# A change to a kernel

A Trainium2 kernel in raw Bass. Each change is traced through the code before it is run; then its result is given, and at the end why.

## The inputs

From the reference program:

~~~python
D_MODEL = 1024
BATCH = 1
SEQ = 512
DEPTH = 2
CHUNK = 64
D_MIX = D_MODEL
N_Q_HEADS = 8
N_KV_HEADS = 2
HEAD_DIM = 64
D_ATTN = N_Q_HEADS * HEAD_DIM
D_KV = N_KV_HEADS * HEAD_DIM
WINDOW = 128
WINDOW_CHUNKS = WINDOW // CHUNK
D_CONV = D_MIX // 4
CONV_WIDTH = 31
D_SC = D_MIX // 4
SC_WIDTH = 3
N_IN = D_ATTN + 2 * D_KV + 2 * D_CONV + 3 * D_SC
D_FF = 2816
RMS_EPS = 1e-6
LN_EPS = 1e-5
NEG_INF = -1e30
kernel_name = "hybrid_conformer_shortconv_swa_sink_encoder"
_drawn_inputs = setup_inputs
def setup_inputs(seed: int = 0) -> dict:
    key = jax.random.key(seed)
    ks = jax.random.split(key, 16)
    nrm = jax.random.normal
    f32 = jnp.float32
    x = nrm(ks[0], (BATCH, SEQ, D_MODEL), f32)
    g_norm = 1.0 + 0.02 * nrm(ks[1], (DEPTH, 3, D_MODEL), f32)
    w_ff_gate = nrm(ks[2], (DEPTH, 2, D_MODEL, D_FF), f32) * D_MODEL ** -0.5
    w_ff_up = nrm(ks[3], (DEPTH, 2, D_MODEL, D_FF), f32) * D_MODEL ** -0.5
    w_ff_down = nrm(ks[4], (DEPTH, 2, D_FF, D_MODEL), f32) * D_FF ** -0.5
    w_in = nrm(ks[5], (DEPTH, D_MODEL, N_IN), f32) * D_MODEL ** -0.5
    w_dw31 = nrm(ks[6], (DEPTH, CONV_WIDTH, D_CONV), f32) * CONV_WIDTH ** -0.5
    b_dw31 = 0.02 * nrm(ks[7], (DEPTH, D_CONV), f32)
    g_ln_conv = 1.0 + 0.02 * nrm(ks[8], (DEPTH, D_CONV), f32)
    b_ln_conv = 0.02 * nrm(ks[9], (DEPTH, D_CONV), f32)
    w_sc3 = nrm(ks[10], (DEPTH, SC_WIDTH, D_SC), f32) * SC_WIDTH ** -0.5
    sinks = 0.5 * nrm(ks[11], (DEPTH, N_Q_HEADS), f32)
    g_grp = 1.0 + 0.02 * nrm(ks[12], (DEPTH, D_MIX), f32)
    w_out = nrm(ks[13], (DEPTH, D_MIX, D_MODEL), f32) * D_MIX ** -0.5
    g_final = 1.0 + 0.02 * nrm(ks[14], (D_MODEL,), f32)
    return {"x": x, "g_norm": g_norm, "w_ff_gate": w_ff_gate, "w_ff_up": w_ff_up,
            "w_ff_down": w_ff_down, "w_in": w_in, "w_dw31": w_dw31, "b_dw31": b_dw31,
            "g_ln_conv": g_ln_conv, "b_ln_conv": b_ln_conv, "w_sc3": w_sc3, "sinks": sinks,
            "g_grp": g_grp, "w_out": w_out, "g_final": g_final}
def setup_inputs(seed=0):
    import zlib
    import numpy as np
    out = dict(_drawn_inputs(seed))
    spreads = {}
    factors = {'g_ln_conv': 4.74, 'b_ln_conv': 4.794, 'sinks': 8.0, 'g_grp': 2.827, 'g_final': 2.886}
    for name, (base, spread) in spreads.items():
        noise = np.random.default_rng([zlib.crc32(name.encode()), seed]).standard_normal(out[name].shape)
        drawn = base * np.exp(spread * noise) if base else spread * noise
        out[name] = __import__('jax').numpy.asarray(drawn.astype(out[name].dtype))
    for name, factor in factors.items():
        out[name] = (out[name] * factor).astype(out[name].dtype)
    return out
~~~

## The kernel

This version passes the check below. Parts that the changes do not touch are left out, as marked.

~~~python
from contextlib import ExitStack
import concourse.bass as bass
from concourse import mybir
F32 = mybir.dt.float32
F32R = mybir.dt.float32r
ALU = mybir.AluOpType
ACT = mybir.ActivationFunctionType
AX = mybir.AxisListType
P = 128
RMS_EPS = 1e-6
LN_EPS = 1e-5
CHUNK = 64
HEADS, KV_HEADS, HEAD_DIM = 8, 2, 64
RAW = 2
RING = 4
def encoder_trunk(nc, x_in, g_norm, w_gate, w_up, w_down, w_in, w_dw31, b_dw31, g_ln, b_ln, w_sc3,
                  sinks, g_grp, w_out, g_final, out):
    _, T, D = x_in.shape
    L, _, _, FF = w_gate.shape
    N_IN = w_in.shape[2]
    KD = D // P
    FT = FF // P
    HALF = FT // 2
    NT = T // P
    UT = N_IN // P
    TAPS = w_dw31.shape[1]
    SC_TAPS = w_sc3.shape[1]
    D_ATTN = HEADS * HEAD_DIM
    D_CONV = w_dw31.shape[2]
    CT = D_CONV // P
    assert (KD, NT, UT, CT) == (8, 4, 16, 2) and T == 512 and FT % 2 == 0 and D_ATTN == 4 * P
    CA, CG, UK, UV, UQ = [0, 2], [1, 3], 4, 5, 6
    SC, SX, SB = [10, 13], [11, 14], [12, 15]
    TWO_BANKS = 10
    COL = D_ATTN + 2 * KV_HEADS * HEAD_DIM
    COLS = ([COL, COL + 2 * P, COL + P, COL + 3 * P, D_ATTN, D_ATTN + P] + [None] * 4
            + [COL + (4 + i) * P for i in (2, 4, 0, 3, 5, 1)])
    GATE_UP, DOWN, W_IN, W_OUT = 0, 2 * FT, 2 * FT + 2 * KD, 2 * FT + 2 * KD + UT
    FFN = [0, W_OUT + KD]
    UNITS = FFN[1] + 2 * FT + 2 * KD
    PROJ = [0, 2 * FT, 2 * FT + UT]
    PROJS = PROJ[2] + 2 * FT
    RES = [0, KD, 2 * KD]
    RESES = 3 * KD
    NORM_FFN0, NORM_MIX, NORM_ATTN, NORM_FFN1 = range(4)
    NORMS = 4
    RSTDS = 3
# ... lines 48 to 55 stand in the diff
    C_GLN = C_BDW + L * CT
    C_BLN = C_GLN + L * CT
    C_SC3 = C_BLN + L * CT
    N_PAR = C_SC3 + L * SC_TAPS * CT
    N_DW = L * TAPS * CT
    assert N_PAR <= P and N_DW <= P and UNITS % RING == 0
    with ExitStack() as ctx:
        def sb(name, shape, dt=F32):
            return ctx.enter_context(nc.sbuf_tensor(name, shape, dt))
        def sem(name):
            return ctx.enter_context(nc.semaphore(name))
        x = sb("x", [P, KD, T])
        xh = sb("xh", [P, KD, T], F32R)
        xl = sb("xl", [P, KD, T], F32R)
# ... lines 70 to 72 left out
        sq = sb("sq", [P, 2, T])
        acc = sb("acc", [P, T])
        rstd = sb("rstd", [P, T])
# ... lines 76 to 78 left out
        par = sb("par", [P, N_PAR])
        dw = sb("dw", [P, N_DW])
# ... lines 81 to 110 left out
        xnat = at("xnat", [P, NT, D])
# ... lines 112 to 118 left out
        RES_BANK, STAT, SCORES, PROBS_T, HEADS_OUT = 4, 6, 2, 4, 7
        raw_landed = [sem(f"raw_landed{i}") for i in range(RAW)]
        in_landed = [sem(f"in_landed{i}") for i in range(NT)]
# ... lines 122 to 146 left out
        in_t = sem("in_t")
        sinks_ready = sem("sinks_ready")
        sig_ready = sem("sig_ready")
# ... lines 150 to 156 stand in the diff
        silu_conv = sem("silu_conv")
        sc_ready = sem("sc_ready")
        sqb_ready = sem("sqb_ready")
# ... lines 160 to 166 left out
        NORM_O = (stat_ready, root_ready, inv_ready, diag_ready, spread_ready, rstd, 0, HEADS_OUT)
# ... lines 168 to 187 left out
        block = ctx.enter_context(nc.Block())
        def apart(eng):
            eng.sem_inc(passed, 1)
# ... lines 191 to 194 left out
        out_attn_v = w_out[:, 0:D_ATTN, :].rearrange("l (h j p) c -> l h p j c", h=2, j=4)
        out_conv_v = w_out[:, D_ATTN:D, :].rearrange("l (g k p) c -> l g p k c", p=P, g=2)
        CONV_G, SC_G, ATTN_G = range(3)
        WO = [(SC_G, 0, 4), (ATTN_G, 0, 2), (ATTN_G, 2, 2), (ATTN_G, 4, 2), (CONV_G, 0, 4),
              (SC_G, 4, 4), (CONV_G, 4, 4), (ATTN_G, 6, 2)]
        UNITS_OF = [[i for i in range(KD) if WO[i][1] <= d < WO[i][1] + WO[i][2]] for d in range(KD)]
        COMPLETE = [[d for d in range(KD) if UNITS_OF[d][-1] == i] for i in range(KD)]
        GROUP_TILES = [[4, 5], [6, 7], [0, 1, 2, 3]]
# ... lines 203 to 208 stand in the diff
                for dst, src in parts:
                    sp.dma_start(dst, src).then_inc(raw_landed[s], 16)
            def ffn(l, j):
                with sp.Fori(0, FT) as f:
                    n = l * UNITS + FFN[j] + 2 * f
                    for s, v in enumerate((gate_v, up_v)):
                        load(n + s, s, [(raw[:, s, 0:KD, :], v[l, j, :, :, bass.ds(f * P, P)])])
                with sp.Fori(0, KD) as d:
                    n = l * UNITS + FFN[j] + DOWN + 2 * d
                    for s in range(2):
                        load(n + s, s, [(raw[:, s, :, :], down_v[l, j, s, :, :, bass.ds(d * P, P)])])
            with sp.Fori(0, L) as l:
                ffn(l, 0)
                for i in range(UT):
# ... lines 223 to 226 left out
                    else:
                        j = i - UQ
# ... lines 229 to 242 left out
            for t in range(NT):
                for h in range(2):
                    sp.wait_ge(y_read[h], t + 1)
                sp.dma_start(out[0, t * P:(t + 1) * P, :], ynat[:, t, :]).then_inc(out_landed, 16)
            sp.wait_ge(out_landed, 16 * NT)
# ... lines 248 to 257 left out
        def _(pool):
# ... lines 259 to 263 left out
            def sum_squares(read, first, count=KD):
                for i in range(count):
                    pool.wait_ge(sq_ready, first + i + 1)
# ... lines 267 to 271 left out
                    else:
                        pool.wait_ge(acc_ready, first + i)
# ... lines 274 to 276 left out
            with nc.gpsimd.Fori(0, L) as l:
                r, n = KD + l * RESES, l * NORMS
# ... lines 279 to 281 left out
                nc.gpsimd.memset(z[:, :, 0:TAPS - 1], 0.0)
                nc.gpsimd.memset(cx[:, :, 0:SC_TAPS - 1], 0.0)
                nc.gpsimd.memset(probs[:, :, 0:2, CHUNK:P], 0.0).then_inc(pads_zero, 1)
                for p in range(PAIRS):
# ... lines 286 to 288 left out
                    for j in range(1, 4):
                        if j > 1:
                            pool.wait_ge(sqa_sum, l * 3 * PAIRS + 3 * p + j - 1)
                        nc.gpsimd.tensor_tensor(to, sqa[:, 0] if j == 1 else to, sqa[:, j], ALU.add)\
                            .then_inc(sqa_sum, 1)
                sum_squares(n + NORM_MIX + 1, r + RES[1])
# ... lines 295 to 302 stand in the diff
                     (parnat[C_BDW:C_GLN, :], b_dw31.rearrange("l (c p) -> (l c) p", p=P)),
                     (parnat[C_GLN:C_BLN, :], g_ln.rearrange("l (c p) -> (l c) p", p=P)),
                     (parnat[C_BLN:C_SC3, :], b_ln.rearrange("l (c p) -> (l c) p", p=P)),
# ... lines 306 to 308 left out
            for l in range(L):
# ... lines 310 to 313 left out
                loads.append((parnat[c + 4:c + KD, :], grp[l, D_ATTN:D].rearrange("(k p) -> k p", p=P)))
            for dst, src in loads:
                act.dma_start(dst, src).then_inc(par_landed, 16)
            assert len(loads) == PAR_LOADS
            def split(l, n, tiles):
                n, s, landed = n
                act.wait_ge(raw_landed[s % 2], landed)
                act.wait_ge(unit_done, l * UNITS + n + 1)
                nc.scalar.copy(wh[:, s % RING, 0:tiles, :], raw[:, s % RAW, 0:tiles, :]).then_inc(hi_ready, 1)
            def unit(l, n):
                return n, n, l * PER_SLOT[n % 2] + 16 * (n // 2 + 1) + extra(n)
            def loop_unit(l, n0, i, k):
                return n0 + 4 * i + k, k, l * PER_SLOT[k % 2] + 16 * (n0 // 2 + k // 2 + 1) + extra(n0 + k) + 32 * i
            def scaled_x(count, d, column):
                cnt, first = count
                act.wait_ge(x_ready, cnt + 1)
                nc.scalar.activation(xh[:, d, :], x[:, d, :], ACT.Copy, scale=column).then_inc(xh_ready, 1)
# ... lines 331 to 337 left out
            def root(stream, n, features, eps=RMS_EPS):
                stat_s, root_s, _, _, _, _, k, b = stream
                act.wait_ge(stat_s, n + 1)
                nc.scalar.activation(small[:, k, 0, :], bank[b][:, 0:NT], ACT.Sqrt, bias=eps,
                                     scale=1.0 / features).then_inc(root_s, 1)
            def rsqrt_diagonal(stream, n):
                _, _, inv_s, diag_s, _, to, k, _ = stream
                act.wait_ge(inv_s, n + 1)
                for t in range(NT):
                    d = nc.scalar.activation(to[:, t * P:(t + 1) * P], ident[:, :], ACT.Copy,
                                             scale=small[:, k, 1, t:t + 1])
# ... lines 349 to 360 left out
            nc.scalar.copy(dw[:, :], bank[STAT][:, P:P + N_DW]).then_inc(const_ready, 1)
# ... lines 362 to 364 left out
            def ffn(l, j, last_tiles, last_ahead):
# ... lines 366 to 385 left out
                def residual(d, after):
# ... lines 387 to 391 left out
                    xd = x[:, bass.ds(d, 1), :].rearrange("p a t -> p (a t)")
                    xhd = xh[:, bass.ds(d, 1), :].rearrange("p a t -> p (a t)")
                    nc.scalar.activation(xhd, xd, ACT.Copy, scale=par[:, bass.ds(c, 1)]).then_inc(xh_ready, 1)
                    return s, xd
                with nc.scalar.Fori(0, KD // 2 - 1) as i:
                    for h in range(2):
                        s, xd = residual(2 * i + h, None)
                        squares((s, h, False), xd)
                        for k in range(2):
                            split(l, loop_unit(l, base + DOWN + 4, i, 2 * h + k), HALF)
                for h in range(2):
                    s, xd = residual(KD - 2 + h, None)
                    squares((s, h, False), xd)
                    for n in last_ahead[h]:
                        split(l, unit(l, n), last_tiles)
            with nc.scalar.Fori(0, L) as l:
                for n in range(4):
                    split(l, unit(l, n), KD)
# ... lines 410 to 425 stand in the diff
                    act.wait_ge(max_ready, l * PAIRS + p + 1)
                    if p:
                        act.wait_ge(probsT_ready, 2 * (l * PAIRS + p))
                    for kv in range(2):
                        for g in range(4):
                            keys = CHUNK if p == 0 and g < 2 else P
                            i = 4 * kv + g
                            nc.scalar.activation(probs[:, kv, g, 0:keys], bank[SCORES + kv][:, g * P:g * P + keys],
                                                 ACT.Exp, bias=soft[:, S_NEG, p, i:i + 1], scale=HEAD_DIM ** -0.5,
                                                 accum_out=soft[:, S_SUM, p, i:i + 1])
                    nc.scalar.activation(soft[:, S_ES, p, :], soft[:, S_SINK, p, :], ACT.Exp).then_inc(exp_ready, 1)
                def normalise(p):
                    act.wait_ge(den_ready, l * PAIRS + p + 1)
                    for i in range(8):
                        pr = probs[:, i // 4, i % 4, :]
                        t = nc.scalar.activation(pr, pr, ACT.Copy, scale=soft[:, S_R, p, i:i + 1])
                    t.then_inc(probs_ready, 1)
                def copy_probsT(p):
                    for kv in range(2):
                        act.wait_ge(probsT_ready, 2 * (l * PAIRS + p) + kv + 1)
                        if p:
                            act.wait_ge(o_ready, l * PAIRS + p)
                        nc.scalar.copy(probsT[:, kv, :, :].rearrange("p g q -> p (g q)"), bank[PROBS_T + kv][:, :])\
                            .then_inc(probsT_read, 1)
# ... lines 450 to 461 left out
                def root_b(norm, eps=RMS_EPS):
                    root(NORM_B, l * NORMS_B + norm, D_CONV, eps)
                def diagonal_b(norm):
                    rsqrt_diagonal(NORM_B, l * NORMS_B + norm)
                def read_heads(p):
                    act.wait_ge(o_ready, l * PAIRS + p + 1)
                    nc.scalar.copy(uq[:, 2 * p:2 * p + 2, :, :].rearrange("p c j q -> p (c j q)"),
                                   bank[HEADS_OUT][:, :]).then_inc(o_read, 1)
                    heads_squares(p)
                def high_y(tiles, y0, ready0):
                    for i, t in enumerate(tiles):
                        act.wait_ge(y_ready, l * KD + ready0 + i + 1)
                        nc.scalar.copy(chunked(yh[:, y0 + i, :], t), tile(t)).then_inc(yh_ready, 1)
                for b in range(2):
                    act.wait_ge(v_t, 2 * l + b + 1)
# ... lines 477 to 516 stand in the diff
                    apart(act)
                    nc.scalar.activation(u[:, CA[c], :], u[:, CA[c], :], ACT.Silu,
                                         bias=par[:, bass.ds(l * CT + C_BLN + c, 1)],
                                         scale=par[:, bass.ds(l * CT + C_GLN + c, 1)]).then_inc(silu_conv, 1)
                for c in range(CT):
                    act.wait_ge(silu_conv, l * CT + c + 1)
                    squares_b(NORM_CONV, c, u[:, CA[c], :])
                root_b(NORM_CONV)
                diagonal_b(NORM_CONV)
                high_y(CA, 4, Y_FIRST[CONV_G])
                for i in range(KD):
                    for d in COMPLETE[i]:
# ... lines 529 to 531 left out
                        nc.scalar.activation(xh[:, d, :], x[:, d, :], ACT.Copy,
                                             scale=par[:, bass.ds(l * 3 * KD + C_NORM + 2 * KD + d, 1)])\
# ... lines 534 to 542 left out
            for t in range(NT):
                act.wait_ge(y_t, 2 * t + 1)
                if t == 0:
                    act.wait_ge(inv_ready, L * NORMS + 1)
# ... lines 547 to 549 left out
        def _(dve):
            dve.sem_inc(lo_ready, RAW)
            dve.sem_inc(proj_read, 4)
            def split(l, n, s, tiles):
                dve.wait_ge(hi_ready, l * UNITS + n + 1)
                nc.vector.tensor_tensor(wl[:, s % RING, 0:tiles, :], raw[:, s % RAW, 0:tiles, :],
                                        wh[:, s % RING, 0:tiles, :].bitcast(F32), ALU.subtract)\
                    .then_inc(lo_ready, 1)
            def low_x(cnt, d, column):
# ... lines 559 to 561 left out
                nc.vector.scalar_tensor_tensor(out=ld, in0=xd, scalar=column, in1=hd.bitcast(F32),
                                               op0=ALU.mult, op1=ALU.subtract).then_inc(xl_ready, 1)
# ... lines 564 to 579 left out
            def ffn(l, j, last_tiles, last_ahead):
                base = FFN[j]
                def hidden(f, ahead):
# ... lines 583 to 587 left out
                    nc.vector.tensor_tensor(gate[:, :], bank[b][:, :], rstd[:, :], ALU.mult).then_inc(gate_ready, 1)
# ... lines 589 to 591 left out
                    nc.vector.tensor_tensor(prod[:, :], bank[b + 1][:, :], rstd[:, :], ALU.mult).then_inc(proj_read, 2)
# ... lines 593 to 596 left out
                    nc.vector.tensor_tensor(prod[:, :], gate[:, :], prod[:, :], ALU.mult).then_inc(prod_ready, 1)
# ... lines 598 to 610 left out
                def residual(d, h):
                    r = l * RESES + RES[2 * j] + d
                    dve.wait_ge(unit_done, l * UNITS + base + DOWN + 2 * d + RING + 2)
                    xd = x[:, bass.ds(d, 1), :].rearrange("p a t -> p (a t)")
                    nc.vector.scalar_tensor_tensor(out=xd, in0=bank[RES_BANK + h][:, :], scalar=0.5, in1=xd,
                                                   op0=ALU.mult, op1=ALU.add).then_inc(x_ready, 1)
                    low_x(KD + r, d, par[:, bass.ds(l * 3 * KD + C_NORM + (2 * j + 1) * KD + d, 1)])
                with nc.vector.Fori(0, KD // 2 - 1) as i:
                    for h in range(2):
                        residual(2 * i + h, h)
                        for k in range(2):
                            split(l, 4 * i + base + DOWN + 4 + 2 * h + k, 2 * h + k, HALF)
                for h in range(2):
# ... lines 624 to 630 stand in the diff
                ffn(l, 0, KD, [(W_IN, W_IN + 1), (W_IN + 2, W_IN + 3)])
                inverse(NORM_A, l * NORMS + NORM_MIX)
                dve.wait_ge(rstd_ready, l * RSTDS + 2)
# ... lines 634 to 639 left out
                def take(i):
                    dve.wait_ge(unit_done, l * UNITS + W_IN + i + 1 + RING)
                    b = i % 4 if i < TWO_BANKS else i % 2
                    if UQ <= i < UQ + 4:
                        nc.vector.tensor_tensor(uq[:, :, i - UQ, :], chunked(bank[b][:, :], i), chunked(rstd[:, :], i),
                                                ALU.mult).then_inc(proj_read, 1)
                    else:
                        nc.vector.tensor_tensor(u[:, i, :], bank[b][:, :], rstd[:, :], ALU.mult).then_inc(proj_read, 1)
                def taken(i):
                    dve.wait_ge(proj_read, l * PROJS + PROJ[1] + i + 1 + 4)
                def chunked(ap, t):
                    return ap.rearrange("p (n q) -> p n q", q=CHUNK) if UQ <= t < UQ + 4 else ap
# ... lines 652 to 673 stand in the diff
                        sc = bank[SCORES + kv][:, :].rearrange("p (g k) -> p g k", k=P)
                        if p == 0:
                            nc.vector.reduce_max(soft[:, S_MAX, p, 4 * kv:4 * kv + 2], sc[:, 0:2, 0:CHUNK], axis=AX.X)
# ... lines 677 to 680 left out
                    sk = sink[:, bass.ds(l * KV_HEADS * 4, KV_HEADS * 4)]
                    steps_done()
                    step(nc.vector.scalar_tensor_tensor(out=soft[:, S_M, p, :], in0=soft[:, S_MAX, p, :],
                                                        scalar=HEAD_DIM ** -0.5, in1=sk, op0=ALU.mult, op1=ALU.max))
                    steps_done()
                    nc.vector.tensor_scalar(soft[:, S_NEG, p, :], soft[:, S_M, p, :], -1.0, None, ALU.mult)
                    nc.vector.tensor_tensor(soft[:, S_SINK, p, :], sk, soft[:, S_M, p, :], ALU.subtract)\
                        .then_inc(max_ready, 1)
                def invert_sums(p):
                    dve.wait_ge(exp_ready, l * PAIRS + p + 1)
                    step(nc.vector.tensor_tensor(soft[:, S_DEN, p, :], soft[:, S_SUM, p, :], soft[:, S_ES, p, :],
                                                 ALU.add))
                    steps_done()
                    nc.vector.reciprocal(soft[:, S_R, p, :], soft[:, S_DEN, p, :]).then_inc(den_ready, 1)
                def scale_y(tiles, y0, stream, n):
                    dve.wait_ge(stream[4], n + 1)
                    apart(dve)
                    for i, t in enumerate(tiles):
                        nc.vector.scalar_tensor_tensor(out=tile(t), in0=tile(t),
                                                       scalar=par[:, bass.ds(l * KD + C_GRP + y0 + i, 1)],
                                                       in1=chunked(bank[stream[7]][:, :], t), op0=ALU.mult,
                                                       op1=ALU.mult).then_inc(y_ready, 1)
                def low_y(tiles, y0, ready0):
                    for i, t in enumerate(tiles):
                        dve.wait_ge(yh_ready, l * KD + ready0 + i + 1)
                        nc.vector.tensor_tensor(chunked(yl[:, y0 + i, :], t), tile(t),
                                                chunked(yh[:, y0 + i, :].bitcast(F32), t), ALU.subtract)\
                            .then_inc(yl_ready, 1)
                def short_conv(c):
                    a, b = SC[c], SB[c]
                    step(nc.vector.tensor_tensor(cx[:, c, SC_TAPS - 1:SC_TAPS - 1 + T], u[:, a, :], u[:, SX[c], :],
                                                 ALU.mult))
                    for t in range(SC_TAPS):
                        steps_done()
                        w = par[:, bass.ds(l * SC_TAPS * CT + C_SC3 + CT * t + c, 1)]
                        if t == 0:
                            step(nc.vector.tensor_scalar(u[:, a, :], cx[:, c, 0:T], w, None, ALU.mult))
                        else:
                            step(nc.vector.scalar_tensor_tensor(out=u[:, a, :], in0=cx[:, c, t:t + T], scalar=w,
                                                                in1=u[:, a, :], op0=ALU.mult, op1=ALU.add))
# ... lines 721 to 784 stand in the diff
                        .then_inc(ln_ready, 1)
                inverse(NORM_B, l * NORMS_B + NORM_CONV)
                scale_y(CA, 4, NORM_B, l * NORMS_B + NORM_CONV)
                low_y(CA, 4, Y_FIRST[CONV_G])
                assert own[0] == VEC_STEPS
                for i in range(KD):
                    if COMPLETE[i]:
                        dve.wait_ge(unit_done, l * UNITS + W_OUT + i + 1 + RING)
                        for d in COMPLETE[i]:
                            nc.vector.tensor_tensor(x[:, d, :], bank[d][:, :], x[:, d, :], ALU.add).then_inc(x_ready, 1)
                        for d in COMPLETE[i]:
                            low_x(KD + l * RESES + RES[1] + d, d,
                                  par[:, bass.ds(l * 3 * KD + C_NORM + 2 * KD + d, 1)])
                    split(l, W_OUT + 4 + i, i % 4, KD)
                ffn(l, 1, None, [(), ()])
            for d in range(KD):
                c = C_NORM + 3 * L * KD + d
                nc.vector.tensor_scalar(yT[:, d, :], x[:, d, :], par[:, c:c + 1], None, ALU.mult).then_inc(y_scaled, 1)
            inverse(NORM_A, L * NORMS)
            dve.wait_ge(inv_ready, L * NORMS + 1)
            for t in range(NT):
                dve.wait_ge(y_t, 2 * t + 2)
                nc.vector.tensor_scalar(ynat[:, t, T:2 * T], bank[2 * (t % 2) + 1][:, :], small[:, 0, 1, t:t + 1], None,
                                        ALU.mult).then_inc(y_read[1], 1)
        @block.tensor
        def _(pe):
            pe.sem_inc(unit_done, RING)
# ... lines 812 to 815 left out
            for d in range(KD):
                if d >= 2:
                    pe.wait_ge(x_ready, d - 1)
                for t in range(NT):
                    if d == 0:
                        pe.wait_ge(in_landed[t], 16)
                    mm = nc.tensor.transpose(bank[RES_BANK + d % 2][:, t * P:(t + 1) * P],
                                             xnat[:, t, d * P:(d + 1) * P], ident[:, :])
                mm.then_inc(in_t, 1)
            def tile_product(o, s, k, ah, al, first, last):
# ... lines 826 to 837 stand in the diff
                    for i, tile in enumerate(tiles):
                        mm = nc.tensor.matmul(bank[stream[7]][:, t:t + 1], tile[:, t * P:(t + 1) * P], ones[:, 0:1],
                                              start=i == 0, stop=i == len(tiles) - 1)
# ... lines 841 to 844 left out
            def spread(stream, n):
                _, _, _, diag_s, spread_s, src, _, b = stream
                pe.wait_ge(diag_s, n + 1)
                nc.tensor.matmul(bank[b][:, :], ones[:, :], src[:, :], start=True, stop=True).then_inc(spread_s, 1)
            def project_pair(l, n, q, h, done, between):
                for k in range(2):
                    projection(l, n + k, 2 * h + k, 2 * h + k, l * PROJS + q + k + 1, done)
                    if k == 0:
                        between()
            def pair(l, n, q, h, done):
                for k in range(2):
                    projection(l, n + k, 2 * h + k, 2 * h + k, l * PROJS + q + k + 1, done)
            def ffn(l, j):
                base, q0 = FFN[j], PROJ[2 * j]
                done = l * RESES + (0, 2 * KD)[j]
                project_pair(l, base, q0, 0, done, lambda: stat(done + KD))
                spread(NORM_A, l * NORMS + (NORM_FFN0, NORM_FFN1)[j])
                pair(l, base + 2, q0 + 2, 1, done)
                with nc.tensor.Fori(1, FT // 2) as i:
                    for h in range(2):
                        pair(l, 4 * i + base + 2 * h, 4 * i + q0 + 2 * h, h, done)
# ... lines 866 to 877 left out
                                                  f == 0, f == FT - 1)
                            mm.then_inc(unit_done, 1)
# ... lines 880 to 888 stand in the diff
                def spread_b(norm):
                    spread(NORM_B, l * NORMS_B + norm)
                def scores(p):
                    if p:
                        pe.wait_ge(exp_ready, l * PAIRS + p)
                    for kv in range(2):
                        rows = slice(64 * kv, 64 * kv + 64)
                        for c in range(2):
                            n = 2 * p + c
                            k0 = max(0, (n - 1) * CHUNK)
                            keys = (n + 1) * CHUNK - k0
                            for pr in range(2):
                                g = (2 * c + pr) * P
                                mm = nc.tensor.matmul(
                                    bank[SCORES + kv][:, g:g + keys],
                                    uq[rows, n, 2 * pr:2 * pr + 2, :].rearrange("p j q -> p (j q)"),
                                    u[rows, UK, k0:k0 + keys], start=True, stop=True)
                    mm.then_inc(scores_ready, 1)
                def transpose_probs(p):
                    pe.wait_ge(probs_ready, l * PAIRS + p + 1)
                    if p:
                        pe.wait_ge(probsT_read, 2 * (l * PAIRS + p))
                    else:
                        pe.wait_ge(v_ready, 2 * l + 2)
                    for kv in range(2):
                        for g in range(4):
                            mm = nc.tensor.transpose(bank[PROBS_T + kv][:, g * P:(g + 1) * P], probs[:, kv, g, :],
                                                     ident[:, :])
                        mm.then_inc(probsT_ready, 1)
                def heads(p):
                    if p:
                        pe.wait_ge(o_read, l * PAIRS + p)
                    for kv in range(2):
                        pe.wait_ge(probsT_read, 2 * (l * PAIRS + p) + kv + 1)
                        apart(pe)
                        for c in range(2):
                            n = 2 * p + c
                            K = CHUNK if n == 0 else P
                            mm = nc.tensor.matmul(bank[HEADS_OUT][64 * kv:64 * kv + 64, c * 256:(c + 1) * 256],
                                                  vtok[0:K, n, 64 * kv:64 * kv + 64],
                                                  probsT[0:K, kv, 2 * c:2 * c + 2, :], start=True, stop=True)
                    mm.then_inc(o_ready, 1)
                def project_y(i, between={}):
                    g, d0, n = WO[i]
                    tiles = GROUP_TILES[g]
                    pe.wait_ge(lo_ready, l * UNITS + W_OUT + i + 1 + RAW)
                    for dd in range(n):
                        for k, y in enumerate(tiles):
                            pe.wait_ge(yl_ready, l * KD + Y_FIRST[g] + k + 1)
                            mm = tile_product(bank[d0 + dd][:, :], i % RING, k * n + dd, yh[:, y, :], yl[:, y, :],
                                              i == UNITS_OF[d0 + dd][0] and k == 0,
                                              i == UNITS_OF[d0 + dd][-1] and k == len(tiles) - 1)
                        if dd in between:
                            between[dd]()
                    mm.then_inc(unit_done, 1)
                take_in(0)
                stat(done + KD)
                take_in(1)
                spread(NORM_A, l * NORMS + NORM_MIX)
                for i in range(2, 11):
                    take_in(i)
                pe.wait_ge(proj_read, l * PROJS + PROJ[1] + 10 + 4)
                for b in range(2):
                    for i in range(4):
                        t0 = max(0, (4 * b + i - 1) * CHUNK)
                        mm = nc.tensor.transpose(bank[PROBS_T + b][:, i * P:(i + 1) * P], u[:, UV, t0:t0 + P],
                                                 ident[:, :])
# ... lines 956 to 985 stand in the diff
                                              stop=c == CT - 1)
                    mm.then_inc(mean_ready, 1)
                def stat_ln():
                    pe.wait_ge(ln_ready, l * 2 * CT + CT)
                    stat_b(NORM_LN)
                def stat_conv():
                    pe.wait_ge(ln_ready, (l + 1) * 2 * CT)
# ... lines 993 to 1003 stand in the diff
            def tokens(t):
                for h in range(2):
# ... lines 1006 to 1013 left out
            pe.wait_ge(acc_ready, L * RESES + KD)
            sum_features(NORM_A, [acc])
# ... lines 1016 to 1022 stand in the diff
def kernel(**inputs):
    import numpy as _np
# ... lines 1025 to 1038 left out
~~~

## The check

Each version is built for the chip and then run in the instruction-level simulator with its race detector on. The run must end, and the outputs must be finite and agree with the reference within bounds. A version can fail by a data race, a semaphore race, a deadlock, NaN or inf, wrong values, a read of memory that it has not written, or a refusal by the build. The simulator fills memory that was never written with NaN and refuses most reads of bytes that still belong to an earlier tile. The race detector takes semaphore waits and drains, with what follows from them, as order. Queue order serves between TensorE's matmuls and transposes, except in the row-tile case below; on another engine it does not order a compute instruction's write after an earlier compute instruction's read, whatever the distance. It also counts as data races, when nothing orders them, two engines on one PSUM bank and 32-partition quadrant, reads included; two matmuls from different row tiles of one tiling mode into one bank and quadrant; and two Pool instructions in which different Q7 cores both read or both write the same 16 partitions, the cores being counted from each operand's start partition. A wait on an engine's compute instruction covers its earlier compute instructions. Most reads of SBUF or PSUM bytes last written under another tensor's name are refused, padding included.

## Change 1, to the kernel above

~~~diff
--- before.py
+++ after.py
@@ -48,8 +48,9 @@
     NORM_SC, NORM_LN, NORM_CONV = range(3)
     NORMS_B = 3
     PAIRS = T // (2 * CHUNK)
-    TAP_BLOCKS = [2, 3, 2, 3, 2, 3, 2, 2, 1, 2, 1, 1, 2, 1, 3]
-    assert sum(TAP_BLOCKS) == TAPS - 1
+    TAP_BLOCKS = [(0, 4, 0), (0, 4, 0)] + [(n, 0, 0) for n in (2, 3, 2, 3, 2, 3, 1, 1, 1, 2, 1, 1)] \
+        + [(0, 0, n) for n in (2, 4, 2)]
+    assert all(sum(b[0] + b[1 + c] for b in TAP_BLOCKS) == TAPS - 1 for c in range(CT))
     C_NORM = 0
     C_GRP = C_NORM + 3 * L * KD + KD
     C_BDW = C_GRP + L * KD
@@ -150,7 +151,7 @@
         pads_zero = sem("pads_zero")
         gated = sem("gated")
         first_tap = sem("first_tap")
-        conv_step = sem("conv_step")
+        conv_step = [sem(f"conv_step{c}") for c in range(CT)]
         vec_step = sem("vec_step")
         mean_ready = sem("mean_ready")
         ln_ready = sem("ln_ready")
@@ -203,6 +204,8 @@
         Y_FIRST = [6, 0, 2]
         @block.sync
         def _(sp):
+            for t in range(NT):
+                sp.dma_start(xnat[:, t, :], x_in[0, t * P:(t + 1) * P, :]).then_inc(in_landed[t], 16)
             def load(n, s, parts):
                 sp.wait_ge(lo_ready, n + 1)
                 apart(sp)
@@ -295,8 +298,6 @@
                 sum_squares(n + NORM_FFN1 + 1, r + RES[2])
         @block.scalar
         def _(act):
-            for t in range(NT):
-                act.dma_start(xnat[:, t, :], x_in[0, t * P:(t + 1) * P, :]).then_inc(in_landed[t], 16)
             grp = g_grp
             loads = [(parnat[C_NORM:C_NORM + 3 * L * KD, :], g_norm.rearrange("l i (k p) -> (l i k) p", p=P)),
                      (parnat[C_NORM + 3 * L * KD:C_GRP, :], g_final.rearrange("(k p) -> k p", p=P)),
@@ -410,16 +411,15 @@
                 ffn(l, 0, KD, [(W_IN, W_IN + 1), (W_IN + 2, W_IN + 3)])
                 rsqrt(l * NORMS + NORM_MIX)
                 for m in range(CT):
-                    for k in range(2):
-                        split(l, unit(l, W_IN + 4 + 2 * m + k), KD)
+                    split(l, unit(l, W_IN + 4 + 2 * m), KD)
                     act.wait_ge(proj_read, l * PROJS + PROJ[1] + 2 * m + 2 + 4)
                     nc.scalar.activation(u[:, CG[m], :], u[:, CG[m], :], ACT.Sigmoid).then_inc(sig_ready, 1)
-                for c in range(CT):
-                    act.wait_ge(gated, l * CT + c + 1)
+                    split(l, unit(l, W_IN + 5 + 2 * m), KD)
+                    act.wait_ge(gated, l * CT + m + 1)
                     apart(act)
-                    nc.scalar.activation(u[:, CA[c], :], z[:, c, 0:T], ACT.Identity,
-                                         scale=dw[:, bass.ds(l * TAPS * CT + c, 1)],
-                                         bias=par[:, bass.ds(l * CT + C_BDW + c, 1)]).then_inc(first_tap, 1)
+                    nc.scalar.activation(u[:, CA[m], :], z[:, m, 0:T], ACT.Identity,
+                                         scale=dw[:, bass.ds(l * TAPS * CT + m, 1)],
+                                         bias=par[:, bass.ds(l * CT + C_BDW + m, 1)]).then_inc(first_tap, 1)
                 for i in range(4, 11):
                     split(l, unit(l, W_IN + 4 + i), KD)
                 def exps(p):
@@ -477,40 +477,40 @@
                     nc.scalar.copy(vtok[:, 4 * b:4 * b + 4, :].rearrange("p n d -> p (n d)"), bank[PROBS_T + b][:, :])\
                         .then_inc(v_ready, 1)
                 exps(0)
+                normalise(0)
                 split(l, unit(l, W_IN + 15), KD)
-                normalise(0)
                 copy_probsT(0)
+                exps(1)
+                normalise(1)
                 split(l, unit(l, W_OUT + 0), KD)
-                exps(1)
+                read_heads(0)
                 split(l, unit(l, W_OUT + 1), KD)
-                normalise(1)
-                read_heads(0)
-                split(l, unit(l, W_OUT + 2), KD)
                 copy_probsT(1)
                 exps(2)
                 normalise(2)
-                split(l, unit(l, W_OUT + 3), KD)
+                split(l, unit(l, W_OUT + 2), KD)
                 read_heads(1)
                 copy_probsT(2)
+                exps(3)
+                normalise(3)
+                split(l, unit(l, W_OUT + 3), KD)
+                read_heads(2)
+                copy_probsT(3)
                 for c in range(CT):
                     act.wait_ge(sc_ready, l * CT + c + 1)
                     squares_b(NORM_SC, c, u[:, SB[c], :])
-                exps(3)
-                read_heads(2)
-                normalise(3)
                 root_b(NORM_SC)
                 diagonal_b(NORM_SC)
-                copy_probsT(3)
                 read_heads(3)
+                root(NORM_O, l * NORMS + NORM_ATTN, D_ATTN)
                 high_y(SB, 6, Y_FIRST[SC_G])
-                root(NORM_O, l * NORMS + NORM_ATTN, D_ATTN)
                 rsqrt_diagonal(NORM_O, l * NORMS + NORM_ATTN)
+                high_y([UQ + i for i in range(2)], 0, Y_FIRST[ATTN_G])
                 for c in range(CT):
                     act.wait_ge(ln_ready, l * 2 * CT + c + 1)
                     squares_b(NORM_LN, c, u[:, CA[c], :])
-                high_y([UQ + i for i in range(2)], 0, Y_FIRST[ATTN_G])
+                high_y([UQ + i for i in range(2, 4)], 2, Y_FIRST[ATTN_G] + 2)
                 root_b(NORM_LN, LN_EPS)
-                high_y([UQ + i for i in range(2, 4)], 2, Y_FIRST[ATTN_G] + 2)
                 diagonal_b(NORM_LN)
                 for c in range(CT):
                     act.wait_ge(ln_ready, l * 2 * CT + CT + c + 1)
@@ -624,7 +624,6 @@
                     residual(KD - 2 + h, h)
                     for n in last_ahead[h]:
                         split(l, n, n, last_tiles)
-            CONV_STEPS = CT * (TAPS - 1)
             with nc.vector.Fori(0, L) as l:
                 for n in range(4):
                     split(l, n, n, KD)
@@ -652,22 +651,19 @@
                 def tile(t):
                     return uq[:, :, t - UQ, :] if UQ <= t < UQ + 4 else u[:, t, :]
                 def taps(block):
-                    first = 1 + sum(TAP_BLOCKS[:block])
-                    count = TAP_BLOCKS[block]
+                    both, *one = TAP_BLOCKS[block]
+                    first = [1 + sum(b[0] + b[1 + c] for b in TAP_BLOCKS[:block]) for c in range(CT)]
+                    tiles = [c for c in range(CT) if both or one[c]]
+                    count = both or max(one)
                     def tap(c, t):
                         nc.vector.scalar_tensor_tensor(
                             out=u[:, CA[c], :], in0=z[:, c, bass.ds(t, T)],
                             scalar=dw[:, bass.ds(l * TAPS * CT + CT * t + c, 1)],
-                            in1=u[:, CA[c], :], op0=ALU.mult, op1=ALU.add).then_inc(conv_step, 1)
-                    if block == 0:
-                        for c in range(CT):
-                            dve.wait_ge(first_tap, l * CT + c + 1)
-                            tap(c, first)
-                        first, count = first + 1, count - 1
+                            in1=u[:, CA[c], :], op0=ALU.mult, op1=ALU.add).then_inc(conv_step[c], 1)
                     with nc.vector.Fori(0, count) as t:
-                        for c in range(CT):
-                            dve.wait_ge(conv_step, l * CONV_STEPS + CT * t + CT * (first - 2) + c + 1)
-                            tap(c, t + first)
+                        for c in tiles:
+                            dve.wait_ge(conv_step[c], l * TAPS + t + first[c])
+                            tap(c, t + first[c])
                 def maxima(p):
                     dve.wait_ge(scores_ready, l * PAIRS + p + 1)
                     for kv in range(2):
@@ -721,64 +717,80 @@
                     steps_done()
                     nc.vector.tensor_tensor(u[:, b, :], u[:, b, :], u[:, a, :], ALU.mult)\
                         .then_inc(sc_ready, 1)
-                for m in range(CT):
-                    for k in range(2):
-                        take(2 * m + k)
-                    for k in range(2):
-                        split(l, W_IN + 4 + 2 * m + k, 2 * m + k, KD)
+                def gated_input(m):
                     dve.wait_ge(sig_ready, l * CT + m + 1)
                     if m == 0:
                         dve.wait_ge(pads_zero, l + 1)
                     nc.vector.tensor_tensor(z[:, m, TAPS - 1:TAPS - 1 + T], u[:, CA[m], :], u[:, CG[m], :], ALU.mult)\
                         .then_inc(gated, 1)
+                def first_tap_there(c):
+                    dve.wait_ge(first_tap, l * CT + c + 1)
+                    dve.sem_inc(conv_step[c], 1)
+                take(0)
+                split(l, W_IN + 4, 0, KD)
+                take(1)
+                gated_input(0)
+                split(l, W_IN + 5, 1, KD)
+                first_tap_there(0)
+                taps(0)
+                take(2)
+                split(l, W_IN + 6, 2, KD)
+                taps(1)
+                take(3)
+                gated_input(1)
+                split(l, W_IN + 7, 3, KD)
+                first_tap_there(1)
                 for i in range(4, 10):
                     take(i)
                     split(l, W_IN + 4 + i, i % 4, KD)
-                    taps(i - 4)
+                    taps(i - 2)
                 take(10)
+                maxima(0)
                 split(l, W_IN + 14, 2, KD)
-                maxima(0)
-                taps(6)
+                taps(8)
+                invert_sums(0)
                 take(11)
+                taps(9)
                 split(l, W_IN + 15, 3, KD)
-                invert_sums(0)
-                taps(7)
+                taps(10)
+                maxima(1)
                 take(12)
-                taps(8)
-                maxima(1)
+                invert_sums(1)
                 split(l, W_OUT + 0, 0, KD)
-                taps(9)
+                taps(11)
                 take(13)
-                invert_sums(1)
                 split(l, W_OUT + 1, 1, KD)
+                maxima(2)
                 taken(12)
                 short_conv(0)
-                taps(10)
+                invert_sums(2)
                 take(14)
-                maxima(2)
                 split(l, W_OUT + 2, 2, KD)
-                taps(11)
-                invert_sums(2)
+                taps(12)
+                maxima(3)
                 take(15)
+                taps(13)
+                invert_sums(3)
                 taken(15)
                 short_conv(1)
                 split(l, W_OUT + 3, 3, KD)
-                maxima(3)
-                taps(12)
-                invert_sums(3)
                 inverse(NORM_B, l * NORMS_B + NORM_SC)
-                taps(13)
+                taps(14)
                 scale_y(SB, 6, NORM_B, l * NORMS_B + NORM_SC)
                 low_y(SB, 6, Y_FIRST[SC_G])
-                taps(14)
                 inverse(NORM_O, l * NORMS + NORM_ATTN)
+                taps(15)
+                taps(16)
+                scale_y([UQ, UQ + 1], 0, NORM_O, l * NORMS + NORM_ATTN)
+                low_y([UQ], 0, Y_FIRST[ATTN_G])
                 dve.wait_ge(mean_ready, l + 1)
                 for c in range(CT):
                     nc.vector.scalar_tensor_tensor(out=u[:, CA[c], :], in0=bank[STAT][:, :], scalar=-1.0 / D_CONV,
                                                    in1=u[:, CA[c], :], op0=ALU.mult, op1=ALU.add).then_inc(ln_ready, 1)
-                scale_y([UQ + i for i in range(4)], 0, NORM_O, l * NORMS + NORM_ATTN)
+                scale_y([UQ + 2, UQ + 3], 2, NORM_O, l * NORMS + NORM_ATTN)
+                low_y([UQ + 1], 1, Y_FIRST[ATTN_G] + 1)
+                low_y([UQ + 2, UQ + 3], 2, Y_FIRST[ATTN_G] + 2)
                 inverse(NORM_B, l * NORMS_B + NORM_LN)
-                low_y([UQ + i for i in range(4)], 0, Y_FIRST[ATTN_G])
                 dve.wait_ge(spreadb_ready, l * NORMS_B + NORM_LN + 1)
                 for c in range(CT):
                     nc.vector.tensor_tensor(u[:, CA[c], :], u[:, CA[c], :], bank[STAT][:, :], ALU.mult)\
@@ -826,12 +838,15 @@
                 nc.tensor.matmul(o, wh[:, s, k, :], ah, start=first, stop=False)
                 nc.tensor.matmul(o, wh[:, s, k, :], al, start=False, stop=False)
                 return nc.tensor.matmul(o, wl[:, s, k, :], ah, start=False, stop=last)
-            def projection(l, n, s, b, reads, done):
+            def projection(l, n, s, b, reads, done, halfway=()):
                 pe.wait_ge(lo_ready, l * UNITS + n + 1 + RAW)
                 pe.wait_ge(proj_read, reads)
                 for k in range(KD):
                     pe.wait_ge(xl_ready, done + k + 1)
                     mm = tile_product(bank[b][:, :], s, k, xh[:, k, :], xl[:, k, :], k == 0, k == KD - 1)
+                    if k == KD // 2 - 1:
+                        for small_step in halfway:
+                            small_step()
                 mm.then_inc(unit_done, 1)
             def sum_features(stream, tiles):
                 for t in range(NT):
@@ -880,9 +895,9 @@
             with nc.tensor.Fori(0, L) as l:
                 ffn(l, 0)
                 done = l * RESES + KD
-                def take_in(i):
+                def take_in(i, halfway=()):
                     projection(l, W_IN + i, i % 4, i % 4 if i < TWO_BANKS else i % 2,
-                               l * PROJS + PROJ[1] + i + 1 + (0 if i < TWO_BANKS else 2), done)
+                               l * PROJS + PROJ[1] + i + 1 + (0 if i < TWO_BANKS else 2), done, halfway)
                 def stat_b(norm):
                     pe.wait_ge(sqb_ready, (l * NORMS_B + norm + 1) * CT)
                     sum_features(NORM_B, [sq[:, c, :] for c in range(CT)])
@@ -956,30 +971,27 @@
                     mm.then_inc(v_t, 1)
                 scores(0)
                 take_in(11)
-                take_in(12)
-                transpose_probs(0)
-                scores(1)
+                take_in(12, [lambda: transpose_probs(0), lambda: scores(1)])
+                heads(0)
                 take_in(13)
-                heads(0)
-                take_in(14)
                 transpose_probs(1)
                 scores(2)
-                take_in(15)
+                take_in(14)
                 heads(1)
-                transpose_probs(2)
-                scores(3)
+                take_in(15, [lambda: transpose_probs(2), lambda: scores(3)])
                 heads(2)
+                transpose_probs(3)
                 pe.wait_ge(rstd_ready, l * RSTDS + 2)
                 stat_b(NORM_SC)
-                transpose_probs(3)
+                heads(3)
                 spread_b(NORM_SC)
-                heads(3)
                 def stat_attn():
                     pe.wait_ge(sqa_sum, (l + 1) * 3 * PAIRS)
                     pe.wait_ge(o_read, (l + 1) * PAIRS)
                     sum_features(NORM_O, [prod])
                 def mean():
-                    pe.wait_ge(conv_step, (l + 1) * CONV_STEPS_ALL)
+                    for c in range(CT):
+                        pe.wait_ge(conv_step[c], (l + 1) * TAPS)
                     pe.wait_ge(y_ready, l * KD + Y_FIRST[SC_G] + CT)
                     for c in range(CT):
                         mm = nc.tensor.matmul(bank[STAT][:, :], ones[:, :], u[:, CA[c], :], start=c == 0,
@@ -993,11 +1005,12 @@
                     stat_b(NORM_CONV)
                 pe.wait_ge(proj_read, l * PROJS + PROJ[2] + 4)
                 pe.wait_ge(exp_ready, (l + 1) * PAIRS)
-                project_y(0, {0: stat_attn, 1: mean, 2: lambda: spread(NORM_O, l * NORMS + NORM_ATTN)})
-                stat_ln()
-                project_y(1, {0: lambda: spread_b(NORM_LN)})
-                project_y(2, {1: stat_conv})
-                project_y(3, {0: lambda: spread_b(NORM_CONV)})
+                stat_attn()
+                project_y(0, {0: lambda: spread(NORM_O, l * NORMS + NORM_ATTN), 3: mean})
+                project_y(1, {0: stat_ln})
+                project_y(2, {0: lambda: spread_b(NORM_LN)})
+                project_y(3, {1: stat_conv})
+                spread_b(NORM_CONV)
                 for i in range(4, KD):
                     project_y(i)
                 ffn(l, 1)
@@ -1016,7 +1029,6 @@
             for t in range(1, NT):
                 tokens(t)
 PAR_LOADS = 14
-CONV_STEPS_ALL = 2 * 30
 VEC_STEPS = 3 * 4 + 2 * 4
 _INS = ["x", "g_norm", "w_ff_gate", "w_ff_up", "w_ff_down", "w_in", "w_dw31", "b_dw31",
         "g_ln_conv", "b_ln_conv", "w_sc3", "sinks", "g_grp", "w_out", "g_final"]
~~~

### Trace

1. The hunks, in order.
   - `TAP_BLOCKS` becomes 17 triples (both, only tile 0, only tile 1).
   - `conv_step` becomes one semaphore per tile.
   - The `xnat` DMAs move from ACT to SP (`in_landed`).
   - ACT interleaves splits, sigmoid and first tap per m.
   - ACT softmax, head reads, `high_y` and norms are reordered.
   - `CONV_STEPS` goes, and `taps` is rewritten (z, u[CA], dw).
   - The DVE sequence is reordered, with `first_tap_there` added and the attention `scale_y`/`low_y` cut in pieces.
   - PE `projection`/`take_in` gain `halfway`.
   - PE attention steps, `mean` and the `project_y` hooks move (banks 0-7).
   - `CONV_STEPS_ALL` goes.

2. Tap counts. The both-blocks sum to 2+3+2+3+2+3+1+1+1+2+1+1 = 22. Tile 0 adds 4+4 and tile 1 adds 2+4+2, so each reaches 30 and the assert holds. Calls are 0, 1, then `i - 2` for i = 4..9 giving 2..7, then 8 to 16 once each. For tile 0 `first` is 1, 5, 9, ...; for tile 1 it is 1 at block 2, then 23, 25, 29 at blocks 14 to 16, ending on tap 30. Every tap runs once, in order.

3. Does `conv_step[c]` count right? `first_tap_there` waits `first_tap >= l*CT + c + 1`, then adds 1. Tap 1 waits `l*31 + 1`, tap 2 waits `l*31 + 2`, tap 30 waits `l*31 + 30` and raises it to `(l+1)*31`, which is what `mean` awaits. Could layer 1's `sem_inc` meet a layer 0 wait? DVE passes `mean_ready` first, and PE signals it only after both waits for 31. Each tap waits for the one before, so u[CA] is also safe within the engine. No second increment can meet a wait.

4. `xnat` on SP: `in_landed[t]` still reaches 16 per DMA. SP raw loads could already start beside these DMAs, since DVE seeds `lo_ready` with RAW; an overlap of the two buffers would already have collided. The placement lines are left out.

5. Front of the mixer. DVE: take(0), split +4, take(1), gate 0, split +5, first tap 0, taps(0). ACT: split +4, wait for two takes, sigmoid, split +5, wait `gated`, first tap. DVE's split +4 needs only ACT's split +4, and take(1) follows; no cycle. Gate 0 reads u[0] and u[1]: `sig_ready` follows ACT's wait on `proj_read` for both takes, so the same-engine read is covered. For m = 1, take(2), split +6, taps(1), take(3) precede the gate, and ACT waits `2+2+4`. `pads_zero` is passed before gate 0, and ACT reads z only after `gated`. W_IN = 60, so slots 0..3 match `s`.

6. `halfway` in take_in(12): bank 0 holds an open sum while probabilities go to banks 4-5 and scores(1) to 2-3. The Trainium skill's PSUM page bounds clearing to the output's bank and quadrants, so bank 0's sum survives. take_in(12) needs `proj_read` for takes 0..10; take(10) precedes.
   - transpose_probs(0) needs normalise(0), hence invert_sums(0), which follows maxima(0) and split +14; ACT's split +14 needs unit 10 only.
   - exps(0) and normalise(0) precede ACT's split +15, so nothing waits on unit 12.

7. Could a later pair deadlock?
   - p = 1: DVE maxima(1) waits scores(1), issued inside take_in(12). take(12) needs only that projection's end. ACT copies probsT(0), then exps(1). invert_sums(1) follows take(12); normalise(1) then frees transpose_probs(1) after take_in(13), whose bank needs takes 0..11.
   - p = 2: scores(2) waits `exp_ready` 2. DVE reaches maxima(2) after W_OUT+1's split, for which ACT first does read_heads(0); heads(0) precedes take_in(13). Then invert_sums(2), take(14), with take_in(14) already free after 13 takes.
   - p = 3: take_in(15) needs 14 takes, and its hook needs `probs_ready` 3 and `probsT_read` 4, both set earlier. DVE maxima(3), take(15), invert_sums(3) follow; ACT does read_heads(1), copy_probsT(2), exps(3), normalise(3). heads(2) and transpose_probs(3) complete.

8. Overwrites in that region. exps(p) rewrites `probs` after `probsT_ready >= 2*(l*PAIRS+p)`. scores(p) rewrites banks 2-3 after `exp_ready`, which comes after maxima. heads(p) rewrites bank 7 after `o_read`; copy_probsT(p) rewrites probsT after `o_ready`. read_heads(p) writes uq columns 2p, 2p+1, whose scores are finished. The waits stand inside the helpers and travel with them.

9. Short conv: `taken(12)` demands 13 takes and covers u[10..12]; `taken(15)` covers u[13..15]. Vec steps stay 12 + 8 = 20.

10. SC norm: ACT squares, PE stat_b after transpose_probs(3), ACT root, DVE inverse after split W_OUT+3, ACT diagonal, PE heads(3), then spread. read_heads(3) follows the diagonal on ACT, as PE can issue heads(3) without the spread. `stat_attn` needs `o_read` 4 and `sqa_sum`; root(NORM_O) then precedes high_y(SB). DVE low_y(SB) waits for it, and PE asks for yl only afterwards, so the order closes. The O diagonal overwrites `rstd`, last read by take(15); `inv_ready` comes from a later DVE instruction, which covers it.

11. Output hooks.
    - project_y(0) has four outputs, so hooks 0 and 3 fire. `mean` needs taps(16), which DVE runs before the attention scaling. STAT was read by scale_y(SB), awaited through `y_ready`.
    - project_y(1) needs yl counts 3..6: low_y waits 3, then 4, then 5 and 6, matching ACT's two high_y groups. ACT squares LN between them after `ln_ready`, which needs mean.
    - stat_ln fires after its first output, spread LN in project_y(2), stat_conv in project_y(3), spread CONV after. Each waits on ACT/DVE work placed after low_y of tiles 2-3.
    - Bank 7 is rewritten at project_y(5), after yl 6 proved the second scale_y done. Bank 6 is rewritten after yl for CONV.

12. scale_y pieces: y0 = 0 and 2 select `C_GRP` columns 0,1 and 2,3, as the undivided call did. `mean` now has three consecutive PE waits, which are separate `wait_ge` calls. Some helper bodies (`squares_b`, `heads_squares`) are left out, so their inner waits cannot be checked.

13. Weighing: no cycle, count error or bank overlap was found. The riskiest access is transposing and scoring in the middle of take_in(12), closed by `pe.wait_ge(probs_ready, ...)`, `pe.wait_ge(exp_ready, ...)` and disjoint banks. The forecast is that the version passes.

Verdict before the run: it passes the check (chance of passing: 85 in 100).

### Result

The version passed the check.

## Why change 1 passed

A near version deadlocked:

~~~text
DeadlockException: Deadlock detected!
simulate(): machine quiescent with 13 timeline(s) still parked — deadlock:
  Core 0: DVE waits for ACT, ACT waits for PE, PE waits for DVE.
  The program has branches, so an instruction said to be still to come may never run.
  Core 0: DVE is stuck at I-3646 (Reciprocal, kernel.py:567): rootb_ready (Sem146) is 1 and must be >= 2. ACT I-1517 (Activation, kernel.py:342) adds 1 on each pass of its loop, and ACT is stuck in that loop at I-1570; 2 more instructions would add to it.
[cut]
~~~

From that version to this one:

~~~diff
--- before.py
+++ after.py
@@ -510,6 +510,6 @@
                     act.wait_ge(ln_ready, l * 2 * CT + c + 1)
                     squares_b(NORM_LN, c, u[:, CA[c], :])
+                high_y([UQ + i for i in range(2, 4)], 2, Y_FIRST[ATTN_G] + 2)
                 root_b(NORM_LN, LN_EPS)
-                high_y([UQ + i for i in range(2, 4)], 2, Y_FIRST[ATTN_G] + 2)
                 diagonal_b(NORM_LN)
                 for c in range(CT):
@@ -790,6 +790,6 @@
                 scale_y([UQ + 2, UQ + 3], 2, NORM_O, l * NORMS + NORM_ATTN)
                 low_y([UQ + 1], 1, Y_FIRST[ATTN_G] + 1)
+                low_y([UQ + 2, UQ + 3], 2, Y_FIRST[ATTN_G] + 2)
                 inverse(NORM_B, l * NORMS_B + NORM_LN)
-                low_y([UQ + 2, UQ + 3], 2, Y_FIRST[ATTN_G] + 2)
                 dve.wait_ge(spreadb_ready, l * NORMS_B + NORM_LN + 1)
                 for c in range(CT):
~~~

The most fragile spot is `project_y(1, {0: stat_ln})`. The hook fires only after output 0 has passed all four `yl_ready` waits (3, 4, 5, 6), since `WO[1]` uses the four attention tiles. So PE cannot compute the LN statistics until DVE has run `low_y([UQ + 2, UQ + 3], ...)`, which in turn needs ACT's second attention `high_y`. This version places that `high_y` before `root_b(NORM_LN, LN_EPS)` and that `low_y` before `inverse(NORM_B, l * NORMS_B + NORM_LN)`, so counts 5 and 6 arrive with no LN statistics.

The near version put both after. The message shows DVE at a Reciprocal with `rootb_ready` 1, needing 2: the SC root is done, the LN root is not. ACT is likely inside `root_b(NORM_LN)`, waiting for the statistic, and PE likely at `yl_ready` 5; of these two places the printed part gives only ACT's I-1570, and beside it the engine cycle DVE, ACT, PE, DVE. The rule is in the code: each queue stops at its own wait, so work behind it cannot satisfy an earlier one.

The kernel before the change also had root before `high_y` and inverse before `low_y`. There `stat_ln()` ran between `project_y(0, ...)` and `project_y(1, ...)`, ahead of the attention `yl_ready` waits. Moving only one of the two lines is not run.

On a chip. No chip run of this version is shown, and a pass in the simulator leaves that open.

The trace in hindsight. The forecast was right. Step 11 decided it: it put `stat_ln` after the first output, counted `yl_ready` 3 to 6 and placed the low parts early.

One sentence there is false: "Each waits on ACT/DVE work placed after low_y of tiles 2-3." `stat_ln` waits for `ln_ready` and the LN squares, which stand before that `low_y` and before the second attention `high_y`. What matters is that the LN root and inverse come after them, an order the step never states for the root.

Step 4 on the `xnat` overlap, and the inner waits of step 12, rested on left-out lines; the pass settles those doubts for the simulator only.

To carry over. When a statistics step is moved into a hook inside a product, list every operand wait the product passes before the hook fires, and check that no engine's queue puts the work feeding those waits behind a wait on that statistic.
